# A change to a kernel

A Trainium2 kernel in Tile. Each change is traced through the code before it is run; then its result is given, and at the end why.

## The inputs

From the reference program:

~~~python
D_MODEL = 4096
BATCH = 1
SEQ = 256
DEPTH = 1
MIX_WIDTH = D_MODEL
CONV_WIDTH_CH = MIX_WIDTH // 2
ATTN_HEADS = 16
HEAD_DIM = 128
ATTN_WIDTH = ATTN_HEADS * HEAD_DIM
CONV_KERNEL = 31
DILATED_PATTERNS = ((128, 1), (512, 4), (2048, 16))
ATTN_BLOCK = 128
REL_BUCKETS = 32
REL_MAX_DISTANCE = 1024
NORM_EPS = 1e-6
LN_EPS = 1e-5
NEG_INF = -1e30
IN_SPLITS = (CONV_WIDTH_CH, CONV_WIDTH_CH, CONV_WIDTH_CH,
             ATTN_WIDTH, ATTN_WIDTH, ATTN_WIDTH, ATTN_WIDTH)
IN_WIDTH = sum(IN_SPLITS)
kernel_name = "hybrid_conformer_conv_dilated_window_attn_encoder"
_drawn_inputs = setup_inputs
def setup_inputs(seed: int = 0) -> dict:
    key = jax.random.key(seed)
    ks = jax.random.split(key, 12)
    f32 = jnp.float32
    x = jax.random.normal(ks[0], (BATCH, SEQ, D_MODEL), f32)
    norm_g = 1.0 + 0.02 * jax.random.normal(ks[1], (DEPTH, D_MODEL), f32)
    w_in = jax.random.normal(ks[2], (DEPTH, D_MODEL, IN_WIDTH), f32) * D_MODEL ** -0.5
    q_norm_g = 1.0 + 0.02 * jax.random.normal(ks[3], (DEPTH, HEAD_DIM), f32)
    k_norm_g = 1.0 + 0.02 * jax.random.normal(ks[4], (DEPTH, HEAD_DIM), f32)
    rel_bias = 0.5 * jax.random.normal(ks[5], (REL_BUCKETS, ATTN_HEADS), f32)
    conv_w = jax.random.normal(ks[6], (DEPTH, CONV_KERNEL, CONV_WIDTH_CH), f32) * CONV_KERNEL ** -0.5
    conv_b = 0.02 * jax.random.normal(ks[7], (DEPTH, CONV_WIDTH_CH), f32)
    conv_ln_g = 1.0 + 0.02 * jax.random.normal(ks[8], (DEPTH, CONV_WIDTH_CH), f32)
    conv_ln_b = 0.02 * jax.random.normal(ks[9], (DEPTH, CONV_WIDTH_CH), f32)
    w_out = jax.random.normal(ks[10], (DEPTH, MIX_WIDTH, D_MODEL), f32) * MIX_WIDTH ** -0.5
    return {"x": x, "norm_g": norm_g, "w_in": w_in, "q_norm_g": q_norm_g, "k_norm_g": k_norm_g,
            "rel_bias": rel_bias, "conv_w": conv_w, "conv_b": conv_b, "conv_ln_g": conv_ln_g,
            "conv_ln_b": conv_ln_b, "w_out": w_out}
def setup_inputs(seed=0):
    import zlib
    import numpy as np
    out = dict(_drawn_inputs(seed))
    spreads = {}
    factors = {'norm_g': 7.086,
     'q_norm_g': 8.0,
     'k_norm_g': 8.0,
     'conv_b': 5.978,
     'conv_ln_g': 8.0,
     'conv_ln_b': 8.0}
    for name, (base, spread) in spreads.items():
        noise = np.random.default_rng([zlib.crc32(name.encode()), seed]).standard_normal(out[name].shape)
        drawn = base * np.exp(spread * noise) if base else spread * noise
        out[name] = __import__('jax').numpy.asarray(drawn.astype(out[name].dtype))
    for name, factor in factors.items():
        out[name] = (out[name] * factor).astype(out[name].dtype)
    return out
~~~

## The kernel

This version passes the check below.

~~~python
import math
from collections import deque
from contextlib import ExitStack
import numpy as np
import concourse.bass as bass
import concourse.tile as tile
from concourse import mybir
from concourse._compat import with_exitstack
F32 = mybir.dt.float32
F32R = mybir.dt.float32r
AF = mybir.ActivationFunctionType
ALU = mybir.AluOpType
AX = mybir.AxisListType
P = 128
S = 256
D = 4096
KT = D // P
NH = 16
DH = 128
CW = 2048
TAPS = 31
MID = TAPS // 2
NORM_EPS = 1e-6
LN_EPS = 1e-5
SCALE = DH ** -0.5
NEG = -1e30
RB = 32
NDEL = 2 * S
DVE_STEP, ACT_STEP = 950, 1400
AHEAD = 3
RAW = 3
XN_LOAD = {1 + (5 * c + 1) // 2: c for c in range(8)}
XN_SQUARE = {n + 5 + s: (c, s) for n, c in XN_LOAD.items() for s in range(2)}
EVAC_TABLE = {"conv": AF.Sigmoid, "agv": AF.Silu, "gate": AF.Silu}
C_VAL, C_GLU, C_GATE, C_Q, C_K, C_V, C_AG = (2048 * i for i in range(7))
GROUPS = [("conv", cb, C_GLU + 512 * cb, C_VAL + 512 * cb) for cb in range(4)]
for _hg in range(4):
    GROUPS.append(("agv", _hg, C_AG + 512 * _hg, C_V + 512 * _hg))
    GROUPS.append(("qk", _hg, C_Q + 512 * _hg, C_K + 512 * _hg))
GROUPS += [("gate", gp, C_GATE + 1024 * gp, C_GATE + 1024 * gp + 512) for gp in range(2)]
N_IN = len(GROUPS)
GROUPS += [("out", og, 1024 * og, 1024 * og + 512) for og in range(4)]
VECS = {"conv_b": 0, "ln_g": 16, "ln_b": 32, "q_g": 48, "k_g": 49}
def _relative():
    bucket, pattern = np.zeros(NDEL, np.int64), np.zeros(NDEL, np.float32)
    half, exact, dmax = RB // 2, RB // 4, 1024
    for m in range(NDEL):
        d = m - (S - 1)
        n = abs(d)
        if n < exact:
            b = n
        else:
            b = exact + int(
                np.float32(np.log(np.float32(n) / np.float32(exact)))
                / np.float32(math.log(dmax / exact))
                * np.float32(half - exact)
            )
            b = min(b, half - 1)
        b += half if d > 0 else 0
        bucket[m] = b
        c = int(n <= 64) + int(n % 4 == 0 and n <= 256) + int(n % 16 == 0 and n <= 1024)
        pattern[m] = math.log(c) if c else NEG
    return bucket, pattern
class Lane:
    def __init__(self, width):
        self.gens = deque()
        self.width = width
    def add(self, gen):
        self.gens.append(gen)
    def step(self, left):
        spent = 0
        for gen in list(self.gens)[: self.width]:
            if min(left) <= 0:
                break
            try:
                cost = next(gen) or 0
            except StopIteration:
                self.gens.remove(gen)
                continue
            cost = cost if isinstance(cost, tuple) else (cost, 0)
            for i in range(2):
                left[i] -= cost[i]
            spent += sum(cost)
        return spent
@with_exitstack
def layer_kernel(
    ctx: ExitStack,
    tc: tile.TileContext,
    x,
    x_cols,
    w,
    vecs,
    conv_w,
    bias_rows,
    out,
):
    nc = tc.nc
    xs = x[0].rearrange("(s p) d -> p s d", p=P)
    const = ctx.enter_context(tc.tile_pool(name="const", bufs=1))
    sb = ctx.enter_context(tc.tile_pool(name="sb", bufs=1))
    ps = ctx.enter_context(tc.tile_pool(name="ps", bufs=1, space=bass.MemoryType.PSUM))
    def t4(name):
        return sb.tile([P, 4, 256], F32, tag="c4", bufs=15, name=name)
    def t2(name):
        return sb.tile([P, 512], F32, tag="t2", bufs=6, name=name)
    def h2(name):
        return t2(name).rearrange("p (a b) -> p a b", a=2)
    def side(name):
        return ps.tile([P, 512], F32, tag="side", bufs=4, name=name)
    ones = const.tile([P, P], F32, name="ones")
    nc.vector.memset(ones, 1.0 / CW)
    def rsqrt(src, shape, mul, eps, name):
        n = int(np.prod(shape[1:]))
        tag = "rs_small" if n <= 32 else "rs_big"
        v = sb.tile(shape, F32, tag=tag, bufs=6, name=name + "v")
        r = sb.tile(shape, F32, tag=tag, bufs=6, name=name + "r")
        t = sb.tile(shape, F32, tag=tag, bufs=6, name=name + "t")
        cost = 60 + n
        nc.vector.tensor_scalar(v, src, mul, eps, op0=ALU.mult, op1=ALU.add)
        yield cost
        nc.scalar.activation(r, v, AF.Sqrt)
        yield
        nc.vector.reciprocal(r, r)
        nc.vector.tensor_mul(t, r, r)
        yield 3 * cost
        nc.vector.tensor_mul(t, t, v)
        nc.vector.tensor_scalar(t, t, -0.5, 1.5, op0=ALU.mult, op1=ALU.add)
        nc.vector.tensor_mul(r, r, t)
        yield 3 * cost
        return r
    warm = const.tile([P, 1], F32, name="warm")
    first_x = const.tile([P, KT + S], F32, name="first_x")
    g_cols = first_x[:, 0:KT]
    vec_cols = const.tile([P, 50], F32, name="vec_cols")
    def col(nm, i=0):
        return vec_cols[:, VECS[nm] + i : VECS[nm] + i + 1]
    n_pairs = KT // 2
    groups, n_in = GROUPS, N_IN
    NG = len(groups)
    raw_tiles = {}
    def load_pair(j, cuts=(0, 2048), between=None):
        g, jj = divmod(j, n_pairs)
        if g >= NG:
            return
        if groups[g][0] == "out":
            jj = (jj + n_pairs // 2) % n_pairs
        rt = sb.tile([P, 2048], F32, tag="raw", bufs=RAW, name=f"raw{j}")
        raw_tiles[j] = rt.rearrange("p (k c) -> p k c", k=2)
        for lo, hi in zip(cuts, cuts[1:]):
            nc.sync.dma_start(rt[:, lo:hi], w[g, jj, :, lo:hi])
            if between and hi == 1024:
                between()
    w_split = {}
    def split_w(n):
        if n >= NG * KT:
            return
        j, kk = divmod(n, 2)
        src = raw_tiles[j][:, kk]
        wh = sb.tile([P, 1024], F32R, tag="wh", bufs=AHEAD + 1, name=f"wh{n}")
        wl = sb.tile([P, 1024], F32R, tag="wl", bufs=AHEAD + 1, name=f"wl{n}")
        if n:
            nc.scalar.copy(wh, src)
            nc.vector.tensor_sub(wl, src, wh.bitcast(F32))
        else:
            a, b = slice(0, 512), slice(512, 1024)
            nc.vector.tensor_copy(wh[:, a], src[:, a])
            split_x(0)
            nc.scalar.copy(wh[:, b], src[:, b])
            for c in (a, b):
                nc.vector.tensor_sub(wl[:, c], src[:, c], wh[:, c].bitcast(F32))
        w_split[n] = (wh, wl)
        if kk == 1:
            del raw_tiles[j]
            load_pair(j + RAW)
    xh, xl = {}, {}
    def new_split(k, nm):
        h = sb.tile([P, S], F32R, tag="xh", bufs=KT, name=f"{nm}h{k}")
        l = sb.tile([P, S], F32R, tag="xl", bufs=KT, name=f"{nm}l{k}")
        return h, l
    ss = const.tile([P, 2, 8], F32, name="ss")
    xT, x_chunks = {}, {}
    def load_xT(k0, n, queue):
        t = t4(f"xT{k0}")
        queue.dma_start(
            t[:, :n, :].rearrange("p a b -> p (a b)"),
            x_cols[:, KT + S * k0 : KT + S * (k0 + n)],
        )
        for i in range(n):
            xT[k0 + i] = t[:, i, :]
    def load_x(c):
        t = t4(f"x{c}").rearrange("p a b -> p (a b)").rearrange("p (s d) -> p s d", s=2)
        nc.sync.dma_start(t, xs[:, :, 512 * c : 512 * c + 512])
        x_chunks[c] = t
    def square_x(c, s):
        junk = t2(f"junk{c}_{s}")
        nc.scalar.activation(
            junk, x_chunks[c][:, s, :], AF.Square, accum_out=ss[:, s, c : c + 1]
        )
    def split_x(k):
        h, l = new_split(k, "x")
        src = xT.pop(k)
        nc.scalar.activation(h, src, AF.Copy, scale=g_cols[:, k : k + 1])
        nc.vector.scalar_tensor_tensor(
            l, src, g_cols[:, k : k + 1], h.bitcast(F32), op0=ALU.mult, op1=ALU.subtract
        )
        xh[k], xl[k] = h, l
    state = {}
    def finish_rstd():
        tot = const.tile([P, 2], F32, name="sstot")
        nc.vector.reduce_sum(tot, ss, axis=AX.X)
        r = yield from rsqrt(tot, [P, 2], 1.0 / D, NORM_EPS, "rx")
        keep = const.tile([P, 2], F32, name="rstd")
        nc.vector.tensor_copy(keep, r)
        state["rstd"] = [keep[:, s : s + 1] for s in range(2)]
    gqk = const.tile([P, 1], F32, name="gqk")
    wT = const.tile([P, 16, TAPS], F32, name="wT")
    bias_dram = tc.dram_tile([NH, NDEL], F32, name="bias_dram")
    def setup_gen():
        for _ in range(8):
            yield
        nc.sync.dma_start(vec_cols, vecs)
        nc.sync.dma_start(wT.rearrange("p a b -> p (a b)"), conv_w)
        for _ in range(4):
            yield
        nc.vector.tensor_mul(gqk, col("q_g"), col("k_g"))
        yield
        tb = t4("tb").rearrange("p a b -> p (a b)")[0:NH, :]
        nc.sync.dma_start(tb, bias_rows)
        for _ in range(4):
            yield
        nc.vector.tensor_add(tb[:, :NDEL], tb[:, :NDEL], tb[:, NDEL:])
        nc.sync.dma_start(bias_dram, tb[:, :NDEL])
        yield 600
    aT, cT, mixA = {}, {}, {}
    conv_ready = {}
    def backwards(ap):
        *lead, (step, n) = ap.ap
        return bass.AP(
            tensor=ap.tensor, offset=ap.offset + (n - 1) * step, ap=[*lead, [-step, n]]
        )
    def turn(tile_, name, flip=False):
        tmp = t4(name)
        src = tile_.rearrange("p a b -> p (a b)")
        flat = tmp.rearrange("p a b -> p (a b)")
        for s in range(2):
            nc.vector.transpose(flat[:, 512 * s : 512 * s + 512], src[:, 512 * s : 512 * s + 512])
            yield 620
        blocks = flat.rearrange("p (s t b x) -> p s t b x", s=2, t=4, b=4)
        dst = src.rearrange("p (t s a x) -> p s t a x", t=4, s=2, a=4)
        for b in range(4):
            for a in range(4):
                v = blocks[32 * a : 32 * a + 32, :, :, b, :]
                to = 3 - a if flip else a
                nc.scalar.copy(
                    dst[32 * b : 32 * b + 32, :, :, to, :], backwards(v) if flip else v
                )
                if a % 2 == 1:
                    yield 0, 620
    def glu_post(cb, a):
        yield
        yield from turn(a, f"turn_a{cb}")
        aT[cb] = a
        conv_ready[cb] = True
    def conv_gen(cb):
        while cb not in conv_ready:
            yield
        a = aT[cb]
        c = cT[cb] = t4(f"cT{cb}")
        for tp in range(0, 4, 2):
            for t in (tp, tp + 1):
                ch = 4 * cb + t
                nc.vector.tensor_scalar(
                    c[:, t, :], a[:, t, :], wT[:, ch, MID : MID + 1], col("conv_b", ch),
                    op0=ALU.mult, op1=ALU.add,
                )
                yield 335
            for k in range(TAPS):
                sh = k - MID
                if sh == 0:
                    continue
                lo, hi = max(0, -sh), min(S, S - sh)
                for t in (tp, tp + 1):
                    ch = 4 * cb + t
                    nc.vector.scalar_tensor_tensor(
                        c[:, t, lo:hi], a[:, t, lo + sh : hi + sh], wT[:, ch, k : k + 1],
                        c[:, t, lo:hi], op0=ALU.mult, op1=ALU.add,
                    )
                    yield 335
    def bcast4(ap):
        return bass.AP(tensor=ap.tensor, offset=ap.offset, ap=[ap.ap[0], [0, 4], [1, S]])
    def channel_mean(srcs, name):
        tot = sb.tile([P, S], F32, tag="rs_big", bufs=6, name=name + "tot")
        for i, make in enumerate(srcs):
            v = make()
            if i:
                part = sb.tile([P, S], F32, tag="rs_big", bufs=6, name=f"{name}p{i}")
            else:
                part = tot
            nc.vector.reduce_sum(part, v.rearrange("p t s -> p s t"), axis=AX.X)
            yield 1135
            if i:
                nc.vector.tensor_add(tot, tot, part)
                yield 335
        yield
        yield
        pm = side(name + "pm")
        nc.tensor.matmul(pm[:, :S], ones, tot, start=True, stop=True)
        yield
        return pm
    conv_done = {}
    def ln_gen():
        pm = yield from channel_mean([lambda cb=cb: cT[cb] for cb in range(4)], "mu")
        mu = sb.tile([P, S], F32, tag="rs_big", bufs=6, name="mu")
        nc.scalar.copy(mu, pm[:, :S])
        yield
        for cb in range(4):
            nc.vector.tensor_sub(cT[cb], cT[cb], bcast4(mu))
            yield 1135
        def square(cb):
            sq = t4(f"sq{cb}")
            nc.scalar.activation(sq, cT[cb], AF.Square)
            return sq
        pv = yield from channel_mean([lambda cb=cb: square(cb) for cb in range(4)], "va")
        r = yield from rsqrt(pv[:, :S], [P, S], 1.0, LN_EPS, "rc")
        for cb in range(4):
            nc.vector.tensor_mul(cT[cb], cT[cb], bcast4(r))
            yield 1135
        for cb in range(4):
            for t in range(4):
                ch = 4 * cb + t
                nc.scalar.activation(
                    cT[cb][:, t, :], cT[cb][:, t, :], AF.Silu,
                    bias=col("ln_b", ch), scale=col("ln_g", ch),
                )
                if t % 2 == 1:
                    yield 900
            conv_done[cb] = True
    mix_ready = {}
    def gate_post(cb, g):
        yield
        yield from turn(g, f"turn_g{cb}")
        while cb not in conv_done:
            yield
        for t in range(4):
            nc.vector.tensor_mul(cT[cb][:, t, :], cT[cb][:, t, :], g[:, t, :])
            mix_ready[NH + 4 * cb + t] = cT[cb][:, t, :]
            yield 335
    def ag_post(hg, ag):
        yield
        yield from turn(ag, f"turn_ag{hg}")
        mixA[hg] = ag
    vt, qt, kt = {}, {}, {}
    qk_ready = {}
    def qk_norm(hg):
        st = sb.tile([P, 16], F32, tag="rs_small", bufs=6, name=f"ssqk{hg}")
        both = (qt[hg], kt[hg])
        for i, src in enumerate(both):
            sq = t4(f"sq{hg}_{i}")
            nc.scalar.activation(sq, src, AF.Square)
            yield 0, 1000
            yield
            for s in range(2):
                o = 8 * i + 4 * s
                v = sq.rearrange("p a b -> p (a b)")[:, 512 * s : 512 * s + 512]
                nc.vector.reduce_sum(
                    st[:, o : o + 4], v.rearrange("p (h d) -> p h d", h=4), axis=AX.X
                )
                yield 600
        r = yield from rsqrt(st, [P, 16], 1.0 / DH, NORM_EPS, f"rqk{hg}")
        for i, src in enumerate(both):
            for s in range(2):
                v = src.rearrange("p a b -> p (a b)")[:, 512 * s : 512 * s + 512]
                v = v.rearrange("p (h d) -> p h d", h=4)
                a = r[:, 8 * i + 4 * s : 8 * i + 4 * s + 4]
                rb = bass.AP(tensor=a.tensor, offset=a.offset, ap=[a.ap[0], [1, 4], [0, DH]])
                nc.vector.tensor_mul(v, v, rb)
                yield 600
        yield from turn(qt[hg], f"turn_q{hg}", flip=True)
        yield from turn(kt[hg], f"turn_k{hg}")
        yield
        nc.vector.tensor_scalar_mul(kt[hg], kt[hg], gqk)
        yield 650
        qk_ready[hg] = True
    def head_gen(hg, hh):
        h = 4 * hg + hh
        hs = slice(DH * hh, DH * hh + DH)
        while hg not in qk_ready:
            yield
        T = sb.tile([P, 384], F32, tag="toep", bufs=2, name=f"T{h}")
        nc.sync.dma_start(
            T,
            bass.AP(
                tensor=bias_dram.tensor,
                offset=bias_dram.offset + h * NDEL,
                ap=[[1, P], [1, 384]],
            ),
        )
        psc = side(f"psc{h}").rearrange("p (i j) -> p i j", i=2)
        for it in range(2):
            nc.tensor.matmul(
                psc[:, it, :], qt[hg][:, hh, P * it : P * it + P], kt[hg][:, hh, :],
                start=True, stop=True,
            )
        yield
        pr = t2(f"pr{h}")
        pi = pr.rearrange("p (i j) -> p i j", i=2)
        window = bass.AP(tensor=T.tensor, offset=T.offset + P, ap=[T.ap[0], [-P, 2], [1, 256]])
        nc.vector.scalar_tensor_tensor(pi, psc, SCALE, window, op0=ALU.mult, op1=ALU.add)
        nm = sb.tile([P, 2], F32, tag="st", bufs=8, name=f"nm{h}")
        z = sb.tile([P, 2], F32, tag="st", bufs=8, name=f"z{h}")
        nc.vector.reduce_max(nm, pi, axis=AX.X, negate=True)
        yield 1200
        for it in range(2):
            nc.scalar.activation(
                pi[:, it, :], pi[:, it, :], AF.Exp,
                bias=nm[:, it : it + 1], accum_out=z[:, it : it + 1],
            )
        yield 0, 700
        nc.vector.reciprocal(z, z)
        for it in range(2):
            nc.vector.tensor_scalar_mul(pi[:, it, :], pi[:, it, :], z[:, it : it + 1])
        yield 600
        tmp = t2(f"turn_p{h}")
        nc.vector.transpose(tmp, pr)
        yield 620
        blocks = tmp.rearrange("p (i j b x) -> p j i b x", i=2, j=2, b=4)
        dst = pr.rearrange("p (j i a x) -> p j i a x", j=2, i=2, a=4)
        for b in range(4):
            for a in range(4):
                nc.scalar.copy(
                    dst[32 * b : 32 * b + 32, :, :, 3 - a, :],
                    backwards(blocks[32 * a : 32 * a + 32, :, :, b, :]),
                )
            yield 0, 800
        yield
        pT = pr.rearrange("p (j i) -> p j i", j=2)
        po = side(f"po{h}")
        for jt in range(2):
            nc.tensor.matmul(
                po[:, :S], vt[hg][:, jt, hs], pT[:, jt, :], start=jt == 0, stop=jt == 1
            )
        yield
        m = mixA[hg][:, hh, :]
        nc.vector.tensor_mul(m, m, po[:, :S])
        mix_ready[h] = m
        yield 400
    mh, ml = {}, {}
    progress = {"in": -1}
    def mix_split_gen():
        for kk in range(KT):
            while not (kk in mix_ready and progress["in"] >= kk + 2):
                yield
            h, l = new_split(kk, "m")
            src = mix_ready[kk]
            nc.scalar.copy(h, src)
            nc.vector.tensor_sub(l, src, h.bitcast(F32))
            mh[kk], ml[kk] = h, l
            yield 335
    fg, mix_lane, conv_lane = Lane(3), Lane(1), Lane(1)
    fg.add(setup_gen())
    for cb in range(4):
        conv_lane.add(conv_gen(cb))
    conv_lane.add(ln_gen())
    mix_lane.add(mix_split_gen())
    left = [0, 0]
    def pump():
        for i, quota in enumerate((DVE_STEP, ACT_STEP)):
            left[i] = min(left[i] + quota, quota)
        mix_lane.step(left)
        fg.step(left)
        for _ in range(8):
            if not conv_lane.step(left):
                break
    xr_tiles = {}
    def add_out(g, e, s, acc, queues=(nc.sync,)):
        c, n = groups[g][2 + e], 512 // len(queues)
        for i, queue in enumerate(queues):
            t = xr_tiles[(g, e)][:, s, n * i : n * i + n]
            nc.vector.tensor_add(t, t, acc[:, n * i : n * i + n])
            queue.dma_start(out[0][P * s : P * s + P, c + n * i : c + n * i + n], t)
    def evacuate(g, e, accs):
        kind, idx = groups[g][:2]
        rstd = state.get("rstd")
        if kind == "out":
            for s in range(2):
                add_out(g, e, s, accs[s])
            return
        if kind == "conv" and e == 1:
            pair = state["sig"]
        else:
            tile_ = t4(f"{kind}{idx}_{e}")
            pair = tile_.rearrange("p a b -> p (a b)").rearrange("p (s c) -> p s c", s=2)
        for s in range(2):
            t = pair[:, s, :]
            if kind == "conv" and e == 0:
                nc.scalar.activation(t, accs[s], AF.Sigmoid, scale=rstd[s])
                state["sig"], state["sig_tile"] = pair, tile_
            elif kind == "conv":
                nc.vector.scalar_tensor_tensor(t, accs[s], rstd[s], t, op0=ALU.mult, op1=ALU.mult)
            elif kind == "gate" or (kind == "agv" and e == 0):
                nc.scalar.activation(t, accs[s], AF.Silu, scale=rstd[s])
            elif s == 0:
                nc.vector.tensor_scalar_mul(t, accs[s], rstd[s])
            else:
                nc.scalar.activation(t, accs[s], AF.Copy, scale=rstd[s])
        if kind == "conv" and e == 1:
            fg.add(glu_post(idx, state["sig_tile"]))
        elif kind == "gate":
            fg.add(gate_post(2 * idx + e, tile_))
        elif kind == "agv" and e == 0:
            fg.add(ag_post(idx, tile_))
        elif kind == "agv":
            vt[idx] = pair
        elif kind == "qk" and e == 0:
            qt[idx] = tile_
        elif kind == "qk":
            kt[idx] = tile_
            fg.add(qk_norm(idx))
            for hh in range(4):
                fg.add(head_gen(idx, hh))
    accs = {}
    def last_products(n):
        g, k = divmod(n, KT)
        wh, wl = (t[:, 512:] for t in w_split[n])
        for s in range(2):
            a = accs[(g, 1)][s]
            hs, ls = (t[:, P * s : P * s + P] for t in (mh[k], ml[k]))
            nc.tensor.matmul(a, hs, wh, start=False, stop=False)
            nc.tensor.matmul(a, ls, wh, start=False, stop=False)
            nc.tensor.matmul(a, hs, wl, start=False, stop=True)
            add_out(g, 1, s, a, (nc.scalar, nc.sync) if s else (nc.sync,))
    def products(n, e, part):
        g, k = divmod(n, KT)
        if k == 0 and part == 0:
            accs[(g, e)] = [
                ps.tile([P, 512], F32, tag="acc", bufs=4, name=f"acc{g}_{e}_{s}") for s in range(2)
            ]
        if g < n_in:
            h, l = xh[k], xl[k]
        else:
            while k not in mh:
                pump()
            h, l = mh[k], ml[k]
        wp = w_split[n][part][:, 512 * e : 512 * e + 512]
        for s in range(2):
            a = accs[(g, e)][s]
            hs, ls = h[:, P * s : P * s + P], l[:, P * s : P * s + P]
            if part == 0:
                nc.tensor.matmul(a, hs, wp, start=k == 0, stop=False)
                nc.tensor.matmul(a, ls, wp, start=False, stop=False)
            else:
                nc.tensor.matmul(a, hs, wp, start=False, stop=k == KT - 1)
        if part == 1:
            if k == KT - 1:
                evacuate(g, e, accs.pop((g, e)))
            if e == 1:
                del w_split[n]
    nc.scalar.dma_start(first_x, x_cols[:, 0 : KT + S])
    xT[0] = first_x[:, KT:]
    load_pair(0, (0, 512, 1024, 2048), between=lambda: load_xT(1, 1, nc.sync))
    load_xT(2, 2, nc.sync)
    load_pair(1, (0, 1024, 2048))
    load_xT(4, 4, nc.sync)
    load_pair(2)
    load_xT(8, 4, nc.sync)
    nc.scalar.copy(warm, ones[:, 0:1])
    spin = side("spin")
    for _ in range(7):
        nc.tensor.matmul(spin[:, :P], ones, ones, start=True, stop=True)
    split_w(0)
    split_x(1)
    split_w(1)
    for n in range(NG * KT):
        g, k = divmod(n, KT)
        if g == n_in - 1:
            progress["in"] = k
        elif g >= n_in:
            progress["in"] = KT + 2
        if groups[g][0] == "out" and k in (8, 12):
            e = (k - 8) // 4
            c = groups[g][2 + e]
            t = t4(f"xr{g}_{e}").rearrange("p a b -> p (a b)").rearrange("p (s c) -> p s c", s=2)
            nc.sync.dma_start(t, xs[:, :, c : c + 512])
            xr_tiles[(g, e)] = t
        if n == 0:
            for part in range(2):
                for e in range(2):
                    products(n, e, part)
            for m in (2, 3):
                split_x(m)
                split_w(m)
            rstd_steps = finish_rstd()
        else:
            products(n, 0, 0)
            if k == KT - 1:
                products(n, 0, 1)
            if k > 0 and n > 1:
                products(n - 1, 1, 0)
                products(n - 1, 1, 1)
            if n + 3 < KT:
                split_x(n + 3)
            split_w(n + AHEAD)
            if k < KT - 1:
                products(n, 0, 1)
            elif n < NG * KT - 1:
                products(n, 1, 0)
                products(n, 1, 1)
            else:
                last_products(n)
        if n % 4 == 0 and 12 + n < KT:
            load_xT(12 + n, 4, nc.sync)
        if n in XN_LOAD:
            load_x(XN_LOAD[n])
        if n in XN_SQUARE:
            square_x(*XN_SQUARE[n])
        if k == KT - 3 and groups[g][0] in EVAC_TABLE:
            nc.scalar.activation(warm, ones[:, 0:1], EVAC_TABLE[groups[g][0]])
        if 26 <= n <= 28:
            next(rstd_steps)
        elif n == 29:
            list(rstd_steps)
        pump()
def _layout(i):
    def cols(a):
        return a.reshape(-1, P).T
    w_in, w_out = i["w_in"][0], i["w_out"][0]
    n_pairs = KT // 2
    bucket, pattern = _relative()
    w = np.empty((len(GROUPS), n_pairs, P, 2, 2, 512), np.float32)
    for g, (kind, _, *firsts) in enumerate(GROUPS):
        src = w_out if kind == "out" else w_in
        for e, c in enumerate(firsts):
            part = src[:, c : c + 512].reshape(n_pairs, 2, P, 512)
            w[g, :, :, :, e] = part.transpose(0, 2, 1, 3)
    x_cols = i["x"][0].T.reshape(KT, P, S).transpose(1, 0, 2).reshape(P, KT * S)
    vecs = [i[n][0] for n in ("conv_b", "conv_ln_g", "conv_ln_b", "q_norm_g", "k_norm_g")]
    return {
        "x": i["x"],
        "x_cols": np.concatenate([cols(i["norm_g"][0]), x_cols], axis=1),
        "w": w.reshape(len(GROUPS), n_pairs, P, 2048),
        "vecs": np.concatenate([cols(v) for v in vecs], axis=1),
        "conv_w": i["conv_w"][0].T.reshape(16, P, TAPS).transpose(1, 0, 2).reshape(P, -1),
        "bias_rows": np.concatenate(
            [i["rel_bias"].T[:, bucket], np.tile(pattern, (NH, 1))], axis=1
        ),
    }
_OUT = ((1, S, D), "float32")
def kernel(**inputs):
    import concourse.bacc as _bacc
    from concourse.bass_utils import run_bass_kernel_spmd as _run
    nc = _bacc.Bacc("TRN2", target_bir_lowering=False, num_devices=1)
    arrays, args = {}, []
    feed = _layout({name: np.asarray(a) for name, a in inputs.items()})
    for name, a in feed.items():
        a = np.ascontiguousarray(a)
        arrays[f"in_{name}_dram"] = a
        args.append(
            nc.dram_tensor(
                f"in_{name}_dram", a.shape, mybir.dt.from_np(a.dtype), kind="ExternalInput"
            ).ap()
        )
    args.append(
        nc.dram_tensor(
            "out_dram", _OUT[0], mybir.dt.from_np(np.dtype(_OUT[1])), kind="ExternalOutput"
        ).ap()
    )
    with tile.TileContext(nc) as tc, tc.manual_schedule():
        layer_kernel(tc, *args)
    r = _run(nc, [arrays], core_ids=[0])
    return r.results[0]["out_dram"]
~~~

## The check

Each version is built for the chip and then run in the instruction-level simulator with its race detector on. The run must end, and the outputs must be finite and agree with the reference within bounds. A version can fail by a data race, a semaphore race, a deadlock, NaN or inf, wrong values, a read of memory that it has not written, or a refusal by the build. The simulator fills memory that was never written with NaN and refuses most reads of bytes that still belong to an earlier tile. Tile gives a tile its slot at its first write; tiles of one tag take their slots in the order in which the code first writes them, while other ready work may be reordered; a deadlock over slots is found when the kernel is built.

## Change 1, to the kernel above

~~~diff
--- before.py
+++ after.py
@@ -40,6 +40,9 @@
 GROUPS += [("gate", gp, C_GATE + 1024 * gp, C_GATE + 1024 * gp + 512) for gp in range(2)]
 N_IN = len(GROUPS)
 GROUPS += [("out", og, 1024 * og, 1024 * og + 512) for og in range(4)]
+FUSED = (0, 1, 2, 3, 4, 5)
+OUT_ORDER = (8, 9, 0, 10, 1, 11, 2, 6, 3, 7, 4, 12, 5, 13, 14, 15)
+W_SLOTS, W_MORE = 8, 2
 VECS = {"conv_b": 0, "ln_g": 16, "ln_b": 32, "q_g": 48, "k_g": 49}
 def _relative():
     bucket, pattern = np.zeros(NDEL, np.int64), np.zeros(NDEL, np.float32)
@@ -92,7 +95,7 @@
     vecs,
     conv_w,
     bias_rows,
-    out,
+    y,
 ):
     nc = tc.nc
     xs = x[0].rearrange("(s p) d -> p s d", p=P)
@@ -143,7 +146,7 @@
         if g >= NG:
             return
         if groups[g][0] == "out":
-            jj = (jj + n_pairs // 2) % n_pairs
+            jj = (OUT_ORDER[jj] + n_pairs // 2) % n_pairs
         rt = sb.tile([P, 2048], F32, tag="raw", bufs=RAW, name=f"raw{j}")
         raw_tiles[j] = rt.rearrange("p (k c) -> p k c", k=2)
         for lo, hi in zip(cuts, cuts[1:]):
@@ -151,13 +154,12 @@
             if between and hi == 1024:
                 between()
     w_split = {}
+    def ws(name):
+        return sb.tile([P, 1024], F32R, tag="ws", bufs=W_SLOTS, name=name)
     def split_w(n):
-        if n >= NG * KT:
-            return
         j, kk = divmod(n, 2)
         src = raw_tiles[j][:, kk]
-        wh = sb.tile([P, 1024], F32R, tag="wh", bufs=AHEAD + 1, name=f"wh{n}")
-        wl = sb.tile([P, 1024], F32R, tag="wl", bufs=AHEAD + 1, name=f"wl{n}")
+        wh, wl = ws(f"wh{n}"), ws(f"wl{n}")
         if n:
             nc.scalar.copy(wh, src)
             nc.vector.tensor_sub(wl, src, wh.bitcast(F32))
@@ -446,16 +448,48 @@
         yield 400
     mh, ml = {}, {}
     progress = {"in": -1}
+    mx = {}
     def mix_split_gen():
-        for kk in range(KT):
-            while not (kk in mix_ready and progress["in"] >= kk + 2):
+        for i in range(KT):
+            j, odd = OUT_ORDER[i // 2], i % 2
+            kk = 2 * j + odd
+            while not (kk in mix_ready and progress["in"] >= i + 2):
                 yield
+            if j in FUSED:
+                if odd:
+                    yield from mix_fuse(j)
+                continue
             h, l = new_split(kk, "m")
             src = mix_ready[kk]
             nc.scalar.copy(h, src)
             nc.vector.tensor_sub(l, src, h.bitcast(F32))
             mh[kk], ml[kk] = h, l
             yield 335
+    def mix_fuse(j):
+        a0, a1 = mix_ready[2 * j], mix_ready[2 * j + 1]
+        a11, a21, a12, a22 = a0[:, :P], a0[:, P:], a1[:, :P], a1[:, P:]
+        sums = t2(f"mix_sums{j}")
+        s1, s2, s3, s4 = (sums[:, P * i : P * i + P] for i in range(4))
+        nc.vector.tensor_add(s1, a21, a22)
+        nc.vector.tensor_sub(s2, s1, a11)
+        yield 400
+        nc.vector.tensor_sub(s3, a11, a21)
+        nc.vector.tensor_sub(s4, a12, s2)
+        yield 400
+        b0, b1 = new_split(2 * j, "m"), new_split(2 * j + 1, "m")
+        more = sb.tile([P, 2, 512], F32R, tag="c4", bufs=15, name=f"mx{j}")
+        parts = [[b[:, :P] for b in b0], [b[:, P:] for b in b0], b1]
+        parts.append([more[:, i, : 3 * P] for i in range(2)])
+        for (h, l), src in zip(parts, (a11, s1, a1, sums[:, P:])):
+            nc.scalar.copy(h, src)
+            nc.vector.tensor_sub(l, src, h.bitcast(F32))
+            yield 300, 300
+        names = {"a11": parts[0], "s1": parts[1]}
+        names["a12"] = [b[:, :P] for b in b1]
+        names["a22"] = [b[:, P:] for b in b1]
+        for i in range(3):
+            names[f"s{i + 2}"] = [more[:, hl, P * i : P * i + P] for hl in range(2)]
+        mx[j] = names
     fg, mix_lane, conv_lane = Lane(3), Lane(1), Lane(1)
     fg.add(setup_gen())
     for cb in range(4):
@@ -477,14 +511,10 @@
         for i, queue in enumerate(queues):
             t = xr_tiles[(g, e)][:, s, n * i : n * i + n]
             nc.vector.tensor_add(t, t, acc[:, n * i : n * i + n])
-            queue.dma_start(out[0][P * s : P * s + P, c + n * i : c + n * i + n], t)
+            queue.dma_start(y[0][P * s : P * s + P, c + n * i : c + n * i + n], t)
     def evacuate(g, e, accs):
         kind, idx = groups[g][:2]
         rstd = state.get("rstd")
-        if kind == "out":
-            for s in range(2):
-                add_out(g, e, s, accs[s])
-            return
         if kind == "conv" and e == 1:
             pair = state["sig"]
         else:
@@ -519,28 +549,13 @@
             for hh in range(4):
                 fg.add(head_gen(idx, hh))
     accs = {}
-    def last_products(n):
-        g, k = divmod(n, KT)
-        wh, wl = (t[:, 512:] for t in w_split[n])
-        for s in range(2):
-            a = accs[(g, 1)][s]
-            hs, ls = (t[:, P * s : P * s + P] for t in (mh[k], ml[k]))
-            nc.tensor.matmul(a, hs, wh, start=False, stop=False)
-            nc.tensor.matmul(a, ls, wh, start=False, stop=False)
-            nc.tensor.matmul(a, hs, wl, start=False, stop=True)
-            add_out(g, 1, s, a, (nc.scalar, nc.sync) if s else (nc.sync,))
     def products(n, e, part):
         g, k = divmod(n, KT)
         if k == 0 and part == 0:
             accs[(g, e)] = [
                 ps.tile([P, 512], F32, tag="acc", bufs=4, name=f"acc{g}_{e}_{s}") for s in range(2)
             ]
-        if g < n_in:
-            h, l = xh[k], xl[k]
-        else:
-            while k not in mh:
-                pump()
-            h, l = mh[k], ml[k]
+        h, l = xh[k], xl[k]
         wp = w_split[n][part][:, 512 * e : 512 * e + 512]
         for s in range(2):
             a = accs[(g, e)][s]
@@ -555,6 +570,186 @@
                 evacuate(g, e, accs.pop((g, e)))
             if e == 1:
                 del w_split[n]
+    class Out:
+        def __init__(self):
+            self.held = {"ws": 0, "c4": 0}
+            self.tags = {}
+            self.settled = False
+            self.parts = {}
+            self.todo = deque()
+            for u in range((NG - n_in) * n_pairs):
+                og, slot = divmod(u, n_pairs)
+                j = OUT_ORDER[slot]
+                make = self.split_fused if j in FUSED else self.split_plain
+                self.todo.extend((n, f, u) for n, f in make(u))
+        def tile(self, name, of):
+            tag = "ws" if self.held["ws"] < W_SLOTS else "c4"
+            self.held[tag] += 1
+            self.tags.setdefault(of, []).append(tag)
+            bufs = W_SLOTS if tag == "ws" else 15
+            return sb.tile([P, 1024], F32R, tag=tag, bufs=bufs, name=name)
+        def free(self, of):
+            for tag in self.tags.pop(of):
+                self.held[tag] -= 1
+        def step(self, most=W_SLOTS):
+            if not self.todo or sum(self.held.values()) + self.todo[0][0] > most:
+                return False
+            _, f, u = self.todo.popleft()
+            f()
+            if not self.todo or self.todo[0][2] != u:
+                j = n_in * n_pairs + u
+                del raw_tiles[j]
+                load_pair(j + RAW)
+            return True
+        def split_plain(self, u):
+            def part(k):
+                src = raw_tiles[n_in * n_pairs + u][:, k]
+                h, l = self.tile(f"oh{u}_{k}", (u, k)), self.tile(f"ol{u}_{k}", (u, k))
+                nc.scalar.copy(h, src)
+                nc.vector.tensor_sub(l, src, h.bitcast(F32))
+                self.parts[(u, k)] = (h, l)
+            return [(2, lambda k=k: part(k)) for k in range(2)]
+        def split_fused(self, u):
+            kept = {}
+            def halves(name, of):
+                return self.tile(f"{name}_{u}", (u, of)).rearrange("p (a c) -> p a c", a=2)
+            def both(name, src):
+                h, l = halves(f"{name}h", name), halves(f"{name}l", name)
+                nc.scalar.copy(h, src)
+                return h, l
+            def low(h, l, src):
+                nc.vector.tensor_sub(l, src, h.bitcast(F32))
+            def keep(names, h, l):
+                for i, nm in enumerate(names):
+                    self.parts[(u, nm)] = (h[:, i, :], l[:, i, :])
+            def one():
+                r = raw_tiles[n_in * n_pairs + u].rearrange("p k (e c) -> p (k e) c", e=2)
+                kept["r"] = r
+                t13 = kept["t13"] = t4(f"t13_{u}").rearrange("p a b -> p (a b)").rearrange(
+                    "p (a c) -> p a c", a=2
+                )
+                nc.vector.tensor_sub(t13, r[:, 1:4:2, :], r[:, 0:2, :])
+                h, l = both("b", r[:, 0:3:2, :])
+                low(h, l, r[:, 0:3:2, :])
+                keep(("b11", "b21"), h, l)
+            def two():
+                r, t13 = kept["r"], kept["t13"]
+                t24 = kept["t24"] = t4(f"t24_{u}").rearrange("p a b -> p (a b)").rearrange(
+                    "p (a c) -> p a c", a=2
+                )
+                h, l = both("t13", t13)
+                nc.vector.tensor_sub(t24[:, 0, :], r[:, 3, :], t13[:, 0, :])
+                low(h, l, t13)
+                keep(("t1", "t3"), h, l)
+            def three():
+                r, t24 = kept["r"], kept["t24"]
+                nc.vector.tensor_sub(t24[:, 1, :], r[:, 2, :], t24[:, 0, :])
+                hl = halves("b22s", "b22")
+                nc.scalar.copy(hl[:, 0, :], r[:, 3, :])
+                low(hl[:, 0, :], hl[:, 1, :], r[:, 3, :])
+                self.parts[(u, "b22")] = (hl[:, 0, :], hl[:, 1, :])
+            def four():
+                h, l = both("t24", kept["t24"])
+                low(h, l, kept["t24"])
+                keep(("t2", "t4"), h, l)
+            return [(2, one), (2, two), (1, three), (2, four)]
+        def bank(self, og, name, tag):
+            return ps.tile([P, 512], F32, tag=tag, bufs=4, name=f"{name}_{og}")
+        def triple(self, acc, a, b, start, stop):
+            nc.tensor.matmul(acc, a[0], b[0], start=start, stop=False)
+            nc.tensor.matmul(acc, a[1], b[0], start=False, stop=False)
+            nc.tensor.matmul(acc, a[0], b[1], start=False, stop=stop)
+        def before(self):
+            while self.step(W_SLOTS + (W_MORE if self.settled else 0)):
+                pass
+        def run(self):
+            for og in range(NG - n_in):
+                self.group(og)
+        def group(self, og):
+            tags = ("side", "acc") if og % 2 == 0 else ("acc", "side")
+            g = n_in + og
+            one = {n: self.bank(og, n, tags[0]) for n in ("c11", "c21", "c12", "c22")}
+            more = None
+            fused_left = len(FUSED)
+            for slot, j in enumerate(OUT_ORDER):
+                u = og * n_pairs + slot
+                self.settled |= slot == 10
+                if slot == 9:
+                    for e in range(2):
+                        c = groups[g][2 + e]
+                        t = t4(f"xr{g}_{e}").rearrange("p a b -> p (a b)")
+                        t = t.rearrange("p (s c) -> p s c", s=2)
+                        nc.sync.dma_start(t, xs[:, :, c : c + 512])
+                        xr_tiles[(g, e)] = t
+                if j in FUSED:
+                    if more is None:
+                        more = {n: self.bank(og, n, tags[1]) for n in ("m1", "m5", "m6", "m7")}
+                    first, last = fused_left == len(FUSED), fused_left == 1
+                    self.fused(u, j, one, more, first, last)
+                    fused_left -= 1
+                    if last:
+                        self.add_more(g, more)
+                else:
+                    self.plain(g, u, j, one, slot == 0, slot == n_pairs - 1)
+        def fused(self, u, j, one, more, first, last):
+            while j not in mx:
+                pump()
+            a = mx[j]
+            rows = (
+                (more["m1"], "a11", "b11", ""), (one["c11"], "a12", "b21", "b"),
+                (more["m5"], "s1", "t1", ""), (more["m7"], "s3", "t3", "t13"),
+                (one["c12"], "s4", "b22", "b22"),
+                (more["m6"], "s2", "t2", ""), (one["c21"], "a22", "t4", "t24"),
+            )
+            for i, (acc, an, bn, freed) in enumerate(rows):
+                self.before()
+                own = acc in more.values()
+                self.triple(acc, a[an], self.parts.pop((u, bn)), own and first, own and last)
+                if freed:
+                    self.free((u, freed))
+                if i in (2, 5):
+                    pump()
+        def plain(self, g, u, j, one, first, last):
+            for k in (2 * j, 2 * j + 1):
+                while k not in mh:
+                    pump()
+            if last:
+                for e in range(2):
+                    for s in range(2):
+                        for k in range(2):
+                            self.before()
+                            self.plain_block(u, j, k, s, e, one, False, k == 1)
+                        end = g == NG - 1 and (s, e) == (1, 1)
+                        add_out(g, e, s, one[f"c{s + 1}{e + 1}"],
+                                (nc.scalar, nc.sync) if end else (nc.sync,))
+                for k in range(2):
+                    del self.parts[(u, k)]
+                    self.free((u, k))
+                return
+            for k in range(2):
+                for e in range(2):
+                    self.before()
+                    for s in range(2):
+                        self.plain_block(u, j, k, s, e, one, first and k == 0, False)
+                del self.parts[(u, k)]
+                self.free((u, k))
+                pump()
+        def plain_block(self, u, j, k, s, e, one, start, stop):
+            h, l = mh[2 * j + k], ml[2 * j + k]
+            a = (h[:, P * s : P * s + P], l[:, P * s : P * s + P])
+            b = tuple(t[:, 512 * e : 512 * e + 512] for t in self.parts[(u, k)])
+            self.triple(one[f"c{s + 1}{e + 1}"], a, b, start, stop)
+        def add_more(self, g, more):
+            r = [[xr_tiles[(g, e)][:, s, :] for e in range(2)] for s in range(2)]
+            m1, u, v = t2(f"m1s{g}"), t2(f"us{g}"), t2(f"vs{g}")
+            nc.scalar.copy(m1, more["m1"])
+            nc.vector.tensor_add(r[0][1], r[0][1], more["m5"])
+            nc.vector.tensor_add(r[1][1], r[1][1], more["m5"])
+            nc.vector.tensor_add(u, m1, more["m6"])
+            nc.vector.tensor_add(v, u, more["m7"])
+            for dst, src in ((r[0][0], m1), (r[0][1], u), (r[1][0], v), (r[1][1], v)):
+                nc.vector.tensor_add(dst, dst, src)
+    out = Out()
     nc.scalar.dma_start(first_x, x_cols[:, 0 : KT + S])
     xT[0] = first_x[:, KT:]
     load_pair(0, (0, 512, 1024, 2048), between=lambda: load_xT(1, 1, nc.sync))
@@ -570,18 +765,10 @@
     split_w(0)
     split_x(1)
     split_w(1)
-    for n in range(NG * KT):
+    for n in range(n_in * KT):
         g, k = divmod(n, KT)
         if g == n_in - 1:
             progress["in"] = k
-        elif g >= n_in:
-            progress["in"] = KT + 2
-        if groups[g][0] == "out" and k in (8, 12):
-            e = (k - 8) // 4
-            c = groups[g][2 + e]
-            t = t4(f"xr{g}_{e}").rearrange("p a b -> p (a b)").rearrange("p (s c) -> p s c", s=2)
-            nc.sync.dma_start(t, xs[:, :, c : c + 512])
-            xr_tiles[(g, e)] = t
         if n == 0:
             for part in range(2):
                 for e in range(2):
@@ -599,14 +786,15 @@
                 products(n - 1, 1, 1)
             if n + 3 < KT:
                 split_x(n + 3)
-            split_w(n + AHEAD)
+            if n + AHEAD < n_in * KT:
+                split_w(n + AHEAD)
+            else:
+                out.step()
             if k < KT - 1:
                 products(n, 0, 1)
-            elif n < NG * KT - 1:
+            else:
                 products(n, 1, 0)
                 products(n, 1, 1)
-            else:
-                last_products(n)
         if n % 4 == 0 and 12 + n < KT:
             load_xT(12 + n, 4, nc.sync)
         if n in XN_LOAD:
@@ -620,6 +808,8 @@
         elif n == 29:
             list(rstd_steps)
         pump()
+    progress["in"] = KT + 2
+    out.run()
 def _layout(i):
     def cols(a):
         return a.reshape(-1, P).T
~~~

### Trace

1. The hunks in order.
- Constants `FUSED`, `OUT_ORDER`, `W_SLOTS, W_MORE = 8, 2`.
- Argument `out` becomes `y`.
- `load_pair` permutes out pairs by `OUT_ORDER`.
- Tags `wh` and `wl` (4 slots each) become one tag `ws` (8 slots); `split_w` loses its bound.
- `mix_split_gen` follows `OUT_ORDER`; `mix_fuse` makes block sums in `t2`, `xh`, `xl` and a `c4` tile per fused pair.
- `evacuate`, `products` and `last_products` lose the out path.
- Class `Out` holds weight splits in `ws`/`c4`, temporaries `t13`/`t24` in `c4`, PSUM banks in `side`/`acc`, and `add_more`.
- The main loop stops at `n_in * KT` = 448, calls `out.step()` near its end, then `out.run()`.

2. Is the algebra right? From `mix_fuse`: s1=a21+a22, s2=s1-a11, s3=a11-a21, s4=a12-s2. With r ordered b11, b12, b21, b22, `r[:, 1:4:2, :] - r[:, 0:2, :]` gives t1=b12-b11 and t3=b22-b12. Then t2=b22-t1 and t4=b21-t2. Winograd's form has C11=m1+a12·b21, C12=m1+m6+m5+s4·b22, C21=m1+m6+m7+a22·t4, C22=m1+m6+m7+m5. `rows` puts the three lone products in c11, c12 and c21. `add_more` adds m1 to r00, u=m1+m6 and m5 to r01, v=u+m7 to r10, and v and m5 to r11. All four agree.

3. Do indices and names meet? `names["s2".."s4"]` slice `more` at 0, 128 and 256, filled from `sums[:, P:]`, 384 wide: s2, s3, s4. a12/a22 are the halves of b1, a11/s1 the halves of b0. Weight rows: `(OUT_ORDER[jj] + 8) % 16` sends pair 0 (heads) to row pair 8, the attention half, consistent with the old rotation. `OUT_ORDER` lists 0..15 once each. Every operand used at a row is popped under the name that `keep` or `b22` wrote.

4. Can `parts.pop` miss? At n=445, 446, 447 `out.step()` takes two `ws` tiles each: held 6, with pair 447 holding 2, total 8 slots. In slot 0, `before` adds u=1 part 1: held 8. Freeing k=0 leaves 6, so `one` runs for u=2; freeing k=1 admits `two`. In slot 1, freeing k=0 admits `three` (7) and freeing k=1 (5) admits `four` (7), in the `before` ahead of row 0 of slot 2. During slot 2 the frees admit both parts of u=3, then u=4's `one` and `two`. Slot 3 then admits `three`, and `four` arrives at slot 4 row 0. The pattern repeats up to slot 10, because plain and fused slots alternate there; from slot 10 `settled` lets `before` hold two more. Slot 15 uses both its parts at once; four tiles fit. No KeyError.

5. Do `free` calls precede a last read? "b" is freed after b21 (row 1, b11 was row 0), "t13" after t3 with t1 earlier, "b22" after its row, "t24" after t4 with t2 earlier. Each free follows the last matmul. A `c4` weight tile is taken only with eight `ws` held, total at most 10, hence at most 2. Raw tile u is last read in `three` or `part(1)`, and `load_pair(j + RAW)` comes after that.

6. PSUM. In og 0, c11..c22 take all four `side` slots until the end of the group. Could a head still want `side` afterwards? Then the builder would find a slot cycle. c11 is first written after `while k not in mh: pump()` for 16 and 17. That needs `gate_post(0)` step 13: 1 yield, 2 transposes, 8 copies, then t=0 at step 12 and t=1 at step 13. Head 15 writes `po` at its step 11 (psc 1, softmax 2 to 4, transpose 5, four copies 6 to 9, an empty yield 10, `po` 11) and reads it at step 12. `Lane(3)` is FIFO: head 15 was added at the end of group 11, gate 0 at the end of group 12, so head 15 enters no later and is stepped first. Its steps are never fewer than gate 0's. All head tiles in `side` therefore come and finish before c11; the layer-norm users precede `conv_done`, which gate 0 awaits. The order in the code closes it.

7. `more` in og 0 takes `acc`, whose input accumulators are evacuated at the end of group 13. For og 1 the tags swap: `one` takes `acc`, freed by `add_more` at slot 12, and `more` takes `side`, freed by the add-outs of slot 15. No tile needs a slot held past a later access.

8. Accumulation flags. The PSUM page of the Trainium skill says that a first matmul clears the written-bits of its bank and quadrants. Each of the eight tiles is a 2 KiB bank of its own. `one` banks get start at slot 0, k=0 (pair 8, plain, before any fused row); fused rows pass False for them; stop comes in slot 15 at k=1. `more` banks start on pair 0 and stop on pair 5, slot 12. `add_more` follows. `acc in more.values()` should separate distinct tile objects; a special equality is not shown.

9. `xh`/`xl` slots: at index i the test `progress["in"] >= i + 2` holds. A fused pair allocates two at its odd i, never more than i+1 in all, and by the pump of iteration k the input products of e=1 are done through k-1. With progress 34 at the end, i=31 needs 33. No stall.

10. `c4`, 15 slots, is the tight pool. At the end of group 13: cT 4, mixA 4, vt, four gate tiles, two turn temporaries make 15, with qt and kt freed once head 15 issued its scores.
When t13 of u=2 is written, vt is gone and gate 0 is at step 15 or so: cT 4, mixA 4, g1, g2, g3, one or two temporaries, t13 come to 12 or 13, with up to two more for lag.

11. mx0 is allocated after splits 16..19, so cT0 is free: cT 3, mixA 4, g2, g3, two turn temporaries, t24, mx0 make 13, or 15 if g1 and its temporary lag. Later each mx arrives as others go: mixA0 after pair 1, cT1 after 11, mixA3 after 7. Slot 9 loads two `xr` after about 34 mix pumps, when gates 2 and 3 have turned: cT2, cT3, mixA2, mixA3, mx 4 or 5, xr 2, t13/t24 2, about 13. Steady state: 6 mx + 2 xr + 2 extra + 2 temporaries = 12. No overrun is found, but the counts rest on estimated pump pacing.

12. Python termination: `while j not in mx: pump()` depends on heads and gates that are already queued; no generator waits on `Out`. Pair 12 needs gate 2, added at the end of group 13.

13. Legality. Each VectorE add in `add_more` has one PSUM input; ScalarE copies m1 out. All F32R tiles are written by copy or subtract before matmul, and the weight operands are unit-step 512 columns. `more` is 4096 bytes, the size of a `c4` slot; `ws` replaces the same 8 × 4 KiB. Space does not grow.

14. Precision: three-term splits are kept for the sums, and fused pairs are attention pairs only, so Winograd cancellation costs little beyond fp32 level.

15. Weighing: no certain fault found. The riskiest new access is the first write of c11 into `side`, closed by the FIFO lane and by step 11 of the head against step 13 of the gate. The remaining risk is a slot cycle in `c4`. The forecast is a pass.

Verdict before the run: it passes the check (chance of passing: 80 in 100).

### Result

The version passed the check. It also gave the right result on a Trainium2 chip.

## Why change 1 passed

A near version deadlocked:

~~~text
DeadlockException: Deadlock detected!
Tile t13_2_9750 (needed by I-9751, InstTensorTensor from kernel.py::625) is waiting for a slot of tag 'c4' of pool 'sb' (bufs=15); all of that tag's slots are held by agv3_0_7579, agv3_1_7598, cT0_1086, cT1_2022, cT2_2999, cT3_3940, gate0_0_8917, gate0_1_8936, gate1_0_9710, gate1_1_9729, mx2_9163, mx3_9311, mx4_9468, mx5_9646, turn_g0_9677.
Tile po15_9795 (needed by I-9796, InstMatmult from kernel.py::441) is waiting for a slot of tag 'side' of pool 'ps' (bufs=4); all of that tag's slots are held by c11_0_9740, c12_0_9742, c21_0_9741, c22_0_9743.
[cut]
~~~

From that version to this one (the hunks that bear on the fault; 11 others are left out):

~~~diff
--- before.py
+++ after.py
@@ -41,6 +41,6 @@
 N_IN = len(GROUPS)
 GROUPS += [("out", og, 1024 * og, 1024 * og + 512) for og in range(4)]
-FUSED = (2, 3, 4, 5, 6, 7)
-OUT_ORDER = (0, 1, 2, 8, 3, 9, 4, 10, 5, 11, 6, 12, 7, 13, 14, 15)
+FUSED = (0, 1, 2, 3, 4, 5)
+OUT_ORDER = (8, 9, 0, 10, 1, 11, 2, 6, 3, 7, 4, 12, 5, 13, 14, 15)
 W_SLOTS, W_MORE = 8, 2
 VECS = {"conv_b": 0, "ln_g": 16, "ln_b": 32, "q_g": 48, "k_g": 49}
@@ -451,8 +451,9 @@
     mx = {}
     def mix_split_gen():
-        for kk in range(KT):
-            while not (kk in mix_ready and progress["in"] >= kk + 2):
+        for i in range(KT):
+            j, odd = OUT_ORDER[i // 2], i % 2
+            kk = 2 * j + odd
+            while not (kk in mix_ready and progress["in"] >= i + 2):
                 yield
-            j, odd = divmod(kk, 2)
             if j in FUSED:
                 if odd:
~~~

It could most easily have broken over slots: head 15 needs a `side` bank, while `c11` to `c22` keep all four until their group ends.

In this version `OUT_ORDER` begins `8, 9`, so `while k not in mh:` pumps until splits 16 and 17 exist before c11 is written. Those need `gate_post(0)` at its steps 12 and 13. Head 15 sits earlier in the FIFO `fg` lane, and its `po` matmul is step 11 and its read step 12. Its banks and `vt[3]` are therefore finished in code order first. The first `mx` tile comes only after splits 16 to 19, which use up `cT[0]`.

The near version began `0, 1`, with `for kk in range(KT)`. `mh[0]` and `mh[1]` let c11 be written early, and mx2 to mx5 already sat in `c4`. The message shows both ends: t13_2 waits behind agv3_0, agv3_1, four cT, four gates, four mx and turn_g0, 15 in all; po15 waits for `side` behind the four c banks. agv3_1 is `vt[3]`, which po15 reads, so the two waits likely close one cycle. No weight tile stands in that `c4` list, so the `settled` limit is not what this message shows.

The rule, from the check's text and the message: tiles of a tag get slots in code order of first write.

The trace in hindsight. Step 6 decided it, and its step counts recount correctly.

Step 10: "come to 12 or 13" is false. 4 cT, 4 mixA, 3 gates, one or two temporaries and t13 make 13 or 14; its "up to two more for lag" would then reach 16, so it closed nothing.

Step 4: u=4's "`one` and `two`" during slot 2 is false. Row 5's `before` admits `one` (held 8); `two` issues in slot 3's first `before`.

Step 13: "Each VectorE add in `add_more` has one PSUM input" is false: four have one, the loop's four have none.

Steps 10 and 11 rested on guessed pacing, which the pass settles for this schedule. It also settles the doubt in step 8 about `acc in more.values()`.

To carry over. When a reordering makes long-held PSUM or SBUF tiles start earlier, check that every earlier generator still needing that tag has made its first write in code order, and sum all live tiles of the tag at that point.
